# A change to a kernel

A Trainium2 kernel in Tile. Each change is traced through the code before it is run; then its result is given, and at the end why.

## The inputs

From the reference program:

~~~python
D_MODEL = 2048
BATCH = 1
SEQ = 256
DEPTH = 1
CTX_LEN = 256
GRID_W = 64
MIX_WIDTH = D_MODEL
N_MIXERS = 4
GROUP_W = MIX_WIDTH // N_MIXERS
S5_CH = 16
S5_GROUPS = GROUP_W // S5_CH
S5_STATE = 64
S5_DT_MIN = 1e-3
S5_DT_MAX = 1e-1
SG_HEADS = 4
SG_HEAD_DIM = GROUP_W // SG_HEADS
SG_CHUNK = 128
POOL_WINDOWS = (2, 4, 8, 16)
POOL_DIM = GROUP_W // len(POOL_WINDOWS)
M2_HEAD_DIM = 64
M2_HEADS = GROUP_W // M2_HEAD_DIM
M2_STATE = 128
M2_GROUPS = 2
M2_CONV = 4
M2_PAD = (M2_CONV // 2, M2_CONV - 1 - M2_CONV // 2)
M2_CHUNK = 128
M2_XBC = GROUP_W + 2 * M2_GROUPS * M2_STATE
M2_DT_MIN = 1e-3
M2_DT_MAX = 1e-1
IN_SIZES = (GROUP_W, GROUP_W, GROUP_W, GROUP_W, GROUP_W, M2_XBC, 2 * M2_HEADS)
IN_WIDTH = 5 * GROUP_W + M2_XBC + 2 * M2_HEADS
FFN_HIDDEN = ((8 * D_MODEL // 3 + 255) // 256) * 256
FFN_CONV = 3
DEEPNORM_ALPHA = (2 * DEPTH) ** 0.25
DEEPNORM_BETA = (8 * DEPTH) ** -0.25
LN_EPS = 1e-5
RMS_EPS = 1e-5
_first_inputs = setup_inputs
~~~

The reference program's inputs, by name, type and shape:

~~~text
x: float32 [1, 256, 2048]
c: float32 [1, 2048]
ctx: float32 [1, 256, 2048]
c_ctx: float32 [2048]
w_ada: float32 [1, 2048, 12288]
b_ada: float32 [1, 12288]
w_in: float32 [1, 2048, 3600]
w_out: float32 [1, 2048, 2048]
ln1_g: float32 [1, 2048]
ln1_b: float32 [1, 2048]
ln2_g: float32 [1, 2048]
ln2_b: float32 [1, 2048]
s5_a_re: float32 [1, 2, 32, 64]
s5_a_im: float32 [1, 2, 32, 64]
s5_b_re: float32 [1, 2, 32, 64, 16]
s5_b_im: float32 [1, 2, 32, 64, 16]
s5_c_re: float32 [1, 2, 32, 16, 64]
s5_c_im: float32 [1, 2, 32, 16, 64]
s5_log_step: float32 [1, 2, 32]
s5_d: float32 [1, 512]
s5_glu_w: float32 [1, 512, 512]
s5_glu_b: float32 [1, 512]
sg_ln_g: float32 [1, 512]
sg_ln_b: float32 [1, 512]
sg_w: float32 [1, 4, 128, 128]
sg_b: float32 [1, 4, 128]
pool_w: float32 [1, 4, 128, 128]
pool_b: float32 [1, 512]
pool_scale: float32 [1, 512]
m2_conv_w: float32 [1, 4, 1024]
m2_conv_b: float32 [1, 1024]
m2_dt_bias: float32 [1, 2, 8]
m2_a_log: float32 [1, 2, 8]
m2_d: float32 [1, 8]
m2_norm_w: float32 [1, 512]
ffn_w_up: float32 [1, 2048, 11264]
ffn_conv_w: float32 [1, 3, 3, 5632]
ffn_conv_b: float32 [1, 5632]
ffn_w_down: float32 [1, 5632, 2048]
~~~

## The kernel

This version passes the check below. Parts that the changes do not touch are left out, as marked.

~~~python
import math
from contextlib import ExitStack
import numpy as np
import concourse.bass as bass
import concourse.tile as tile
from concourse import mybir
F32 = mybir.dt.float32
F32R = mybir.dt.float32r
I32 = mybir.dt.int32
AF = mybir.ActivationFunctionType
ALU = mybir.AluOpType
P = 128
D = 2048
T = 256
KT = D // P
F = 5632
FT = F // P
ALPHA = 2.0 ** 0.25
LN_EPS = 1e-5
RMS_EPS = 1e-5
G5 = 32
Q = 8
NCH = T // Q
C_ADA = 0
C_LN = 96
C_GLUB = 160
C_PB = 164
C_PS = 168
C_CB = 172
C_CW = 180
C_DC = 212
C_NW = 216
C_FW = 220
C_FB = C_FW + 9 * FT
C_SD = C_FB + FT
NCOL = C_SD + G5
W2_ORDER = [22, 23, 24, 25, 26, 27, 16, 17, 18, 19, 4, 5, 6, 7]
def prep(i):
# ... lines 39 to 44 left out
    wa = np.asarray(i["w_ada"])[0].reshape(KT, P, 6, D)
    wa01 = wa[:, :, :2].reshape(8, 2, P, 2, 4, 8, 2, 32).transpose(5, 0, 2, 1, 4, 3, 6, 7).reshape(8, 8, P, 1024)
    wa24 = wa[:, :, 2:5].reshape(KT, P, 3, 2, 1024).transpose(2, 0, 3, 1, 4)
    wa5 = wa[:, :, 5].reshape(KT, P, 2, 2, KT, 32).transpose(2, 0, 1, 4, 3, 5).reshape(2, KT, P, 1024)
    wi = np.asarray(i["w_in"])[0]
    w1 = pm(np.concatenate([wi[:, :512], wi[:, 2560:2816]], 1))
    wt = pm(wi[:, :3584]).reshape(2, 8, P, 28, P).transpose(3, 0, 2, 1, 4).reshape(28, 2, P, 1024)
    w2 = wt[W2_ORDER]
# ... lines 53 to 58 left out
    def cols(a):
        a = np.asarray(a).reshape(-1, P)
        return a.T
    parts = [pcol(b) for b in np.asarray(i["b_ada"]).reshape(6, D)]
    parts += [pcol(i[n]) for n in ("ln1_g", "ln1_b", "ln2_g", "ln2_b")]
# ... lines 64 to 89 left out
        s = t[:, None]
        m = ((s >= lo) & (s <= hi)).astype(np.float32) / (hi - lo + 1).astype(np.float32)
        m = m - (s == t).astype(np.float32)
        band[:, :, g] = m.reshape(2, P, T)
    band = np.stack([band[0, :, :, :136], band[1, :, :, 120:]], 1).reshape(P, 1088)
    sel = np.repeat(np.eye(8, dtype=np.float32), 64, axis=1)
    out = dict(xT=xT, cT=c, wa01=wa01, wa24=wa24, wa5=wa5, w1=w1, w2=w2, w3=w3, wdt=wdt, wo=wo, wu=wu, wd=wd, pc=pc, s5p=s5p, s5b=s5b,
               s5c=s5c, glu=glu, sgw=sgw, plw=plw, r16=r16, rsg=rsg, cst=cst, band=band, sel=sel)
    return {n: f(a) for n, a in out.items()}
def build(tc, A, out, dbg=None):
    nc = tc.nc
    es = ExitStack()
    V, S, PE, GP, SY = nc.vector, nc.scalar, nc.tensor, nc.gpsimd, nc.sync
    def dump(name, ap):
        if dbg and name in dbg:
            SY.dma_start(out=dbg[name], in_=ap)
    base = es.enter_context(tc.tile_pool(name="base", bufs=1))
    wp = es.enter_context(tc.tile_pool(name="wp", bufs=2))
    psg = es.enter_context(tc.tile_pool(name="psg", bufs=1, space=bass.MemoryType.PSUM))
    dr = es.enter_context(tc.tile_pool(name="dr", bufs=1, space=bass.MemoryType.DRAM))
    lnp = es.enter_context(tc.tile_pool(name="lnp", bufs=1))
    mx = ExitStack()
    M = mx.enter_context(tc.tile_pool(name="M", bufs=1))
    psx = {}
    def banks(main, side_):
        if psx:
            psx["es"].close()
        psx["es"] = ExitStack()
        psx["pool"] = psx["es"].enter_context(tc.tile_pool(name="ps", bufs=1, space=bass.MemoryType.PSUM))
        psx["n"] = dict(main=main, side=side_)
    def bank(name="bank", tag="main"):
        if tag == "pg":
            return psg.tile([P, 512], F32, tag="pg", name=name)
        return psx["pool"].tile([P, 512], F32, tag=tag, name=name, bufs=psx["n"][tag])
    banks(6, 1)
    raws = [(wp, "raw", RAW_BUFS)] * RAW_BUFS
    lpos = [0]
    def load(src, n=1024):
        r = raws[lpos[0] % len(raws)]
        lpos[0] += 1
        t = r[0].tile([P, 1024], F32, tag=r[1], name="raw", bufs=r[2]) if isinstance(r, tuple) else r
        SY.dma_start(out=t[:, :n], in_=src)
        return t
    rings = [[(wp, "wh", W_BUFS, 512)], [(wp, "wl", W_BUFS, 512)]]
    rpos = [0, 0]
    def wtile(n):
        r = rings[n]
        pool, tag, bufs, w = r[rpos[n] % len(r)]
        rpos[n] += 1
        return pool.tile([P, w], F32R, tag=tag, name="wh" if n == 0 else "wl", bufs=bufs)
    def split(src, n=512):
        h, l = wtile(0), wtile(1)
        S.copy(h[:, :n], src)
        V.tensor_sub(out=l[:, :n], in0=src, in1=h[:, :n])
        return h, l
    def pieces(raw, n=1024):
        for o in range(0, n, 512):
            w = min(512, n - o)
            h, l = split(raw[:, o:o + w], w)
            yield o, w, h, l
    def mm3(pt, wh, wl, x, first, last):
        chained(PE.matmul(pt.rearrange("p (n t) -> p n t", n=2), lhsT=wh, rhs=x, start=first, stop=False, skip_group_check=True))
        chained(PE.matmul(pt[:, :T], lhsT=wl, rhs=x[:, 0], start=False, stop=last, skip_group_check=True))
    def both(pt, t):
        S.copy(t, pt[:, T:2 * T])
        tt(t, pt[:, :T], t, AD)
        return t
    def ts(o, i, a, op0, b=None, op1=None):
        if b is None:
            V.tensor_scalar(out=o, in0=i, scalar1=a, scalar2=None, op0=op0)
        else:
            V.tensor_scalar(out=o, in0=i, scalar1=a, scalar2=b, op0=op0, op1=op1)
    def tt(o, a, b, op):
        V.tensor_tensor(out=o, in0=a, in1=b, op=op)
    def stt(o, a, s, b, op0, op1):
        V.scalar_tensor_tensor(out=o, in0=a, scalar=s, in1=b, op0=op0, op1=op1)
    seq = [None]
    def chained(made):
        ins = made.ins
        if seq[0] is not None:
            tc.add_manual_dep(ins, seq[0].name, mybir.DependencyInfo(mybir.DependencyClass.NoSync, mybir.DependencyReason.DATA),
                              reason="order of the products")
        seq[0] = ins
    MU, AD, SU = ALU.mult, ALU.add, ALU.subtract
    lo, hi = slice(0, 64), slice(64, 128)
    ready = set()
    state = dict(credit=0.0, spent=0.0, need=None, done=False)
    def pump(us):
        state["credit"] += us
        while not state["done"] and state["spent"] < state["credit"]:
            if state["need"] is not None and state["need"] not in ready:
                state["spent"] = max(state["spent"], state["credit"] - LAG)
                return
            r = next(side, None)
            if r is None:
                state["done"] = True
            elif isinstance(r, str):
                state["need"] = r
            else:
                state["spent"] += r
    def drain_side():
        pump(1e9)
        assert state["done"], state["need"]
    cst = base.tile([P, 6, P], F32, name="cst")
    pc = base.tile([P, NCOL], F32, name="pc")
    cT = base.tile([P, KT, 2], F32, name="cT")
    sc = base.tile([P, KT, 32], F32, name="sc")
    SY.dma_start(out=cT, in_=A["cT"])
    V.memset(sc, 0.0)
    S.activation(out=sc[:, :, 0:2], in_=cT, func=AF.Silu)
    ident, UI, LI, US, LS, ones = (cst[:, n, :] for n in range(6))
    b1p = base.tile([P, KT], F32, name="b1p")
    mc = base.tile([P, KT, 4], F32, name="mc")
    mm = base.tile([P, 4, KT], F32, name="mm")
    eps = base.tile([P, 2], F32, name="eps")
    V.memset(eps[:, 0:1], LN_EPS)
    V.memset(eps[:, 1:2], RMS_EPS)
    XL = base.tile([P, 2, KT, T], F32R, name="XL")
    shapes = {"xa": [P, 2, 12, T], "xb": [P, 2, 4, T]}
    def ctx_tiles(dtype, name):
        return [base.tile(shapes[t], dtype, tag=t, name=name + t) for t in ("xa", "xb")]
    xc = ctx_tiles(F32R, "c")
    XC = lambda n, k: xc[0][:, n, k] if k < 12 else xc[1][:, n, k - 12]
    mix2 = lambda k: G_["mix"][0][:, :, k] if k < 12 else G_["mix"][1][:, :, k - 12]
    mix = lambda n, k: G_["mix"][0][:, n, k] if k < 12 else G_["mix"][1][:, n, k - 12]
    tab = M.tile([P, 54, G5], F32, tag="tab", name="tab")
    bb = M.tile([P, 2, G5, 16], F32, tag="P4", name="bb")
    C5 = M.tile([P, 2, G5, 16], F32, tag="P5", name="C5")
    pw = M.tile([P, 2, 2, 8, G5], F32, tag="pw", name="pw")
    dtr = M.tile([P, 4, 16], F32, name="dtr")
    Z = M.tile([P, 4096], F32, name="Z")
    def zs(n, shape=None):
        a = Z[:, n * 1024:(n + 1) * 1024]
        if shape is None:
            return a
        names = " ".join("abcd"[:len(shape)])
        return a.rearrange(f"p ({names}) -> p {names}", **dict(zip("abcd", shape)))
    xbc = []
    G_ = {}
    def conv1d(n, pt, ns):
        o = xbc[n]
        pv = pt[:, :ns * T].rearrange("p (s t) -> p s t", s=ns)
        wc = lambda k: pc[:, C_CW + k * 8 + n:C_CW + k * 8 + n + 1]
        S.activation(out=o, in_=pv, func=AF.Identity, scale=wc(2), bias=pc[:, C_CB + n:C_CB + n + 1])
        for k, sh in ((0, 2), (1, 1)):
            stt(o[:, :, sh:], pv[:, :, :T - sh], wc(k), o[:, :, sh:], MU, AD)
        stt(o[:, :, :T - 1], pv[:, :, 1:], wc(3), o[:, :, :T - 1], MU, AD)
        S.activation(out=o, in_=o, func=AF.Silu)
    tabn = [0]
    def tb(n=1):
        s = tab[:, tabn[0]:tabn[0] + n, :]
        tabn[0] += n
        return s[:, 0, :] if n == 1 else s
    def cmul(o_r, o_i, ar_, ai_, br_, bi_, t0, t1):
        tt(t0, ar_, br_, MU)
        tt(t1, ai_, bi_, MU)
        tt(o_r, t0, t1, SU)
        tt(t0, ar_, bi_, MU)
        tt(t1, ai_, br_, MU)
        tt(o_i, t0, t1, AD)
    MAGIC = 12582912.0
    def side_gen():
# ... lines 252 to 254 left out
        Braw = zs(3, (2, G5, 16))
        SY.dma_start(out=cst, in_=A["cst"].rearrange("p (n j) -> p n j", n=6))
        SY.dma_start(out=Braw, in_=A["s5b"].rearrange("p (c g h) -> p c g h", c=2, g=G5))
        SY.dma_start(out=C5, in_=A["s5c"].rearrange("p (c g h) -> p c g h", c=2, g=G5))
        w0, w1_, w2_, w3_, w4_ = tb(), tb(), tb(), tb(), tb()
        def exp_parts(v):
# ... lines 261 to 273 left out
            ts(s_.bitcast(I32), t_.bitcast(I32), 23, ALU.logical_shift_left)
            return q_, s_
        step, er, em1 = tb(), tb(), tb()
        q_, s_ = exp_parts(lstep)
# ... lines 278 to 338 left out
        tu = M.tile([P, 2048], F32, tag="U", name="tu")
        tq = tu[:, 0:1024].rearrange("p (c g h) -> p c g h", c=2, g=G5)
        def gb(a):
            return a.unsqueeze(2).to_broadcast([P, G5, 16])
        cmul(bb[:, 0], bb[:, 1], gb(fr), gb(fi), Braw[:, 0], Braw[:, 1], tq[:, 0], tq[:, 1])
        yield 3.6
# ... lines 345 to 350 left out
        def bt(a, n):
            return a.unsqueeze(1).to_broadcast([P, n, G5])
        sq_r, sq_i = [ar], [ai]
        for d in range(8):
# ... lines 355 to 358 left out
        yield 4.0
        for d in (1, 2):
            n = 2 ** d
            cmul(pn_r[:, n:2 * n, :], pn_i[:, n:2 * n, :], pn_r[:, 0:n, :], pn_i[:, 0:n, :], bt(sq_r[d], n),
                 bt(sq_i[d], n), t8[:, 0, 0:n], t8[:, 1, 0:n])
        pwx, pwo = pw[:, 0], pw[:, 1]
        for c_, src in enumerate((pn_r, pn_i)):
            V.tensor_copy(out=pwx[lo, c_], in_=src[lo, ::-1, :])
            V.tensor_copy(out=pwx[hi, c_], in_=src[hi])
        cmul(t8[:, 0], t8[:, 1], bt(ar, 8), bt(ai, 8), pn_r, pn_i,
             tu[:, 1536:1792].rearrange("p (t g) -> p t g", t=8), tu[:, 1792:2048].rearrange("p (t g) -> p t g", t=8))
        for c_ in range(2):
            V.tensor_copy(out=pwo[lo, c_], in_=t8[lo, c_])
            V.tensor_copy(out=pwo[hi, c_], in_=t8[hi, c_, ::-1, :])
        yield 5.0
        xb = M.tile([P, 3584], F32, tag="XB", name="xb")
        Cbd = xb[:, 0:2048].rearrange("p (c g d h) -> p c g d h", c=2, g=G5, d=2)
        V.memset(xb[:, 0:2048], 0.0)
        for d_, rows in enumerate((lo, hi)):
            V.tensor_copy(out=Cbd[rows, 0, :, d_], in_=C5[rows, 0])
            ts(Cbd[rows, 1, :, d_], C5[rows, 1], -1.0, MU)
        yield 4.0
        K5 = M.tile([P, 2, G5, 16], F32, tag="K5", name="K5")
        tmp = zs(2, (2, 4, 8, 16))
        half = base.tile([P, 4, 2, 4, P], F32, tag="dT", name="half")
        Xm = xb[:, 2048:3072].rearrange("p (c g q h) -> p c g q h", c=2, g=4, q=8)
        mis = []
        sh = [P, 4, 8, 16]
        for e in range(8):
            g = slice(4 * e, 4 * e + 4)
            mi = half[:, e - 4] if e >= 4 else M.tile([P, 2, 4, P], F32, tag=f"q{e}", name="mi")
            mis.append(mi)
            pr, pi = (pwx[:, c_, :, g].rearrange("p q g -> p g q").unsqueeze(3).to_broadcast(sh) for c_ in range(2))
            br, bi = (bb[:, c_, g, :].unsqueeze(2).to_broadcast(sh) for c_ in range(2))
            cmul(Xm[:, 0], Xm[:, 1], pr, pi, br, bi, tmp[:, 0], tmp[:, 1])
            for c_ in range(2):
                pt = bank("tr", "side")
                for n in range(4):
                    PE.transpose(pt[:, n * P:(n + 1) * P], Xm[:, c_, n].rearrange("p q h -> p (q h)"), ident)
                S.copy(mi[:, c_], pt.rearrange("p (g m) -> p g m", g=4))
            pk = bank("pk", "side")
            for c_ in range(2):
                for n in range(4):
                    PE.matmul(pk[32 * n:32 * n + 32, 0:P], lhsT=Cbd[:, c_, 4 * e + n].rearrange("p d h -> p (d h)"),
                              rhs=Xm[:, c_, n].rearrange("p q h -> p (q h)"), start=(c_ == 0), stop=(c_ == 1))
            kt_ = xb[:, 3072 + (e % 2) * P:3072 + (e % 2) * P + P]
            S.copy(kt_, pk[:, 0:P])
            pk = bank("pk", "side")
            PE.transpose(pk[:, 0:P], kt_, ident)
            S.copy(K5[:, :, g], pk[:, :P].rearrange("p (g d h) -> p d g h", g=4, d=2))
            yield 3.6
        yield "u"
        U = M.tile([P, G5, 64], F32, tag="U", name="U")
        for q in range(8):
            (GP, SY, (GP, SY)[q % 2])[BR].dma_start(out=U[q * 16:(q + 1) * 16], in_=G_["dU"].rearrange("(g h) q c -> h q g c", h=16)[:, q])
        Sth = [Z[:, n * 2048:n * 2048 + 2048].rearrange("p (c g k) -> p c g k", c=2, g=16) for n in range(2)]
        for e in range(8):
            g = slice(4 * (e % 4), 4 * (e % 4) + 4)
            St = Sth[e // 4]
            pS = bank("pS", "side")
            for c_ in range(2):
                for n in range(4):
                    PE.matmul(pS[:, (c_ * 4 + n) * 64:(c_ * 4 + n) * 64 + 64], lhsT=mis[e][:, c_, n],
                              rhs=U[:, 4 * e + n], start=True, stop=True)
            pv = pS.rearrange("p (c g s) -> p c g s", c=2, g=4)
            S.copy(St[lo, :, g], pv[lo])
# ... lines 425 to 428 left out
        wk = base.tile([P, 4096], F32, tag="dT", name="wk")
        def scan_level(src, dst, d, g0, n):
            sh = [P, 2, 16, n]
            A_r, A_i = (a_[:, g0:g0 + 16].unsqueeze(1).unsqueeze(3).to_broadcast(sh)
                        for a_ in (sq_r[3 + d], sq_i[3 + d]))
            t0 = wk[:, 0:32 * n].rearrange("p (c g k) -> p c g k", c=2, g=16)
            t1 = wk[:, 1024:1024 + 32 * n].rearrange("p (c g k) -> p c g k", c=2, g=16)
            tt(t0, src, A_r, MU)
            tt(t1, src, A_i, MU)
            tt(dst, dst, t0, AD)
            tt(dst[:, 0], dst[:, 0], t1[:, 1], SU)
            tt(dst[:, 1], dst[:, 1], t1[:, 0], AD)
        for g0 in (0, 16):
# ... lines 442 to 446 left out
            for d in range(4, -1, -1):
                w = 2 ** d
                scan_level(Sg[:, :, :, 31:63:2 * w], Sg[:, :, :, 31 + w:63 + (1 if w == 1 else 0):2 * w], d, g0,
                           16 // w)
                yield 0.3 + 2.2 / w
# ... lines 452 to 460 left out
        zz = M.tile([P, 512], F32, tag="P4", name="zz")
# ... lines 462 to 470 left out
        py = None
        yc = None
        for e in range(8):
            g = slice(4 * e, 4 * e + 4)
            mo = wk[:, 1024 * (e % 2):1024 * (e % 2) + 1024].rearrange("p (c g q h) -> p c g q h", c=2, g=4, q=8)
            tmp = M.tile([P, 2, 4, 8, 16], F32, tag="K5", name="tmp") if e == 0 else tmp
# ... lines 477 to 485 left out
            if e % 4 == 0:
                py = bank("py", "side")
            for n in range(4):
                gg = 4 * e + n
                o = py[32 * n:32 * n + 32, (e % 4) * P:(e % 4) * P + P]
                PE.matmul(o, lhsT=U[:, gg, 32:64], rhs=Tm[:, :, gg, :], start=True, stop=False)
            for c_ in range(2):
                for n in range(4):
# ... lines 494 to 496 left out
            if e % 4 == 3:
                yc = zs(3, (2, 512))
                S.copy(yc[:, e // 4], py)
                pyt = bank("pyt", "side")
                for n in range(4):
                    PE.transpose(pyt[:, n * P:(n + 1) * P], yc[:, e // 4, n * P:(n + 1) * P], ident)
# ... lines 503 to 506 left out
        dY = dr.tile([512, 8, NCH], F32, name="dY")
# ... lines 508 to 511 left out
        wk2 = base.tile([P, 4096], F32, tag="dT", name="wk2")
# ... lines 513 to 518 left out
        vals = M.tile([P, 4, T], F32, tag="P5", name="vals")
        nval = [0, 0]
        def val_tile(w=0):
            nval[w] += 1
            return vals[:, 2 * w + nval[w] % 2]
        def mix_put(k, val):
            S.copy(mix(0, k), val)
            V.tensor_sub(out=mix(1, k), in0=val, in1=mix(0, k))
            dump(f"mix{k}", val)
        r16 = M.tile([P, 32], F32, name="r16")
        GP.dma_start(out=r16, in_=A["r16"].partition_broadcast(P))
        tab2 = M.tile([P, 27, 64], F32, tag="tab", name="tab2")
        tab3 = tab2[:, 14:27].rearrange("p a b -> p (a b)")
        x0, e0, s0, s2, dt, dA, an = (tab2[:, n] for n in range(7))
        b4 = lambda a: a.unsqueeze(1).to_broadcast([P, 4, 16])
# ... lines 534 to 571 left out
        Btk = M.tile([P, 4, 256], F32, tag="K5", name="Btk")
# ... lines 573 to 583 left out
        hsb = base.tile(shapes["xb"], F32, tag="xb", name="hsb")
        hs, h2 = (hsb[:, n].rearrange("p (d g) t -> p d g t", d=2) for n in range(2))
        xde = M.tile([P, 4, 512], F32, tag="U", name="xde")
# ... lines 587 to 611 left out
        yT = M.tile([P, 4, T], F32, tag="P4", name="yT")
        cumr = vals[:, 0]
        GP.dma_start(out=sel[0:8], in_=A["sel"])
        for c_ in range(2):
            tok = slice(c_ * P, (c_ + 1) * P)
            dAm = M.tile([P, 16, P], F32, tag="U", name="dAm")
# ... lines 618 to 621 left out
            E = zs(1, (8, P))
# ... lines 623 to 629 left out
            G = tab3[:, 0:512].rearrange("p (d g i) -> p d g i", d=2, g=2)
            pt = bank("G", "side")
            for g in range(2):
                PE.matmul(pt[:, g * P:(g + 1) * P], lhsT=xbc[4 + g][:, 0, tok], rhs=xbc[6 + g][:, 0, tok],
                          start=True, stop=True)
            for d_, msk in enumerate((UI, LI)):
                tt(G[:, d_], pt[:, :256].rearrange("p (g i) -> p g i", g=2),
# ... lines 637 to 641 left out
            yield 2.0
            pcm = bank("pcm", "side")
            PE.matmul(pcm[0:8, 0:P], lhsT=dA[:, c_ * 16:c_ * 16 + 8], rhs=UI, start=True, stop=True)
            PE.matmul(pcm[0:8, P:2 * P], lhsT=dA[:, c_ * 16 + 8:c_ * 16 + 16], rhs=LI, start=True, stop=True)
            S.copy(cumr[0:8], pcm[0:8, 0:2 * P])
            yps = bank("yps", "side")
            for hh in range(2):
                Wt = M.tile([P, 2, 4, P], F32, tag="K5", name="Wt")
# ... lines 650 to 658 left out
            for d_ in range(2):
                hsrc = hs if d_ == c_ else h2
                pe_, pi_ = bank("pe", "side"), bank("pi", "side")
                for n in range(4):
                    o = slice(n * P, (n + 1) * P)
                    PE.matmul(pe_[:, o], lhsT=sel[0:8, o], rhs=cumr[0:8, d_ * P:(d_ + 1) * P], start=True, stop=True)
                    PE.matmul(pi_[:, o], lhsT=hsrc[:, d_, n // 2, (n % 2) * P:(n % 2) * P + P],
                              rhs=xbc[6 + n // 2][:, 0, tok], start=True, stop=True)
                ec = M.tile([P, 512], F32, tag="pw", name="ec")
                S.activation(out=ec, in_=pe_, func=AF.Exp)
                tt(ec, ec, pi_, MU)
                ev = ec.rearrange("p (n i) -> p n i", n=4)
                if d_ == 0:
                    V.tensor_copy(out=yT[:, :, tok], in_=ev)
                else:
                    tt(yT[:, :, tok], yT[:, :, tok], ev, AD)
                yield 1.0
# ... lines 676 to 681 left out
        glu = M.tile([P, 2048], F32, tag="U", name="glu")
# ... lines 683 to 686 left out
        for n in range(4):
            pt = bank("glu", "side")
            for k in range(4):
                PE.matmul(pt[:, :T], lhsT=glu[:, k * 512 + n * P:k * 512 + n * P + P], rhs=z5[:, k], start=(k == 0), stop=(k == 3))
# ... lines 691 to 700 left out
        for g in range(2):
            sq = vals[:, 2:4]
            tt(sq, yT[:, 2 * g:2 * g + 2], yT[:, 2 * g:2 * g + 2], MU)
            pt = bank("rms", "side")
            tt(sq[:, 0], sq[:, 0], sq[:, 1], AD)
            PE.matmul(pt[:, :T], lhsT=ones, rhs=sq[:, 0], start=True, stop=True)
            rr = tab3[:, 512:768]
            S.activation(out=rr, in_=pt[:, :T], func=AF.Sqrt, scale=1.0 / 256, bias=eps[:, 1:2])
# ... lines 709 to 717 left out
        st6 = M.tile([P, 2, 4, 6], F32, name="st6")
        mv = M.tile([P, 2, 4, 2], F32, name="mv")
# ... lines 720 to 723 left out
        rs = M.tile([P, 2, 4], F32, name="rs")
# ... lines 725 to 734 left out
        for h in range(4):
            pt = bank("sg", "side")
            for c_ in range(2):
                PE.matmul(pt[:, c_ * P:(c_ + 1) * P], lhsT=vv[:, c_, h * P:(h + 1) * P],
                          rhs=sgw[:, h * P:(h + 1) * P], start=True, stop=True)
            vh = vv[:, :, h * P:(h + 1) * P]
            tt(vh, pt[:, :T].rearrange("p (c i) -> p c i", c=2),
# ... lines 742 to 744 left out
        pp = G_["pp"]
        for w in range(4):
            pt = bank("pl", "side")
            for s in range(2):
                c0, c1 = (0, 136) if s == 0 else (120, T)
                PE.matmul(pt[:, c0:c1], lhsT=pp[:, s, w * P:(w + 1) * P],
                          rhs=band[:, (4 * s + w) * 136:(4 * s + w + 1) * 136], start=(s == 0), stop=(s == 1),
                          skip_group_check=True)
            pd = val_tile(1)
            S.copy(pd, pt[:, :T])
            pt = bank("pl2", "side")
            PE.matmul(pt[:, :T], lhsT=plw[:, w * P:(w + 1) * P], rhs=pd, start=True, stop=True)
            val = val_tile()
            ts(val, pt[:, :T], pc[:, C_PB + w:C_PB + w + 1], AD, pc[:, C_PS + w:C_PS + w + 1], MU)
            mix_put(8 + w, val)
            yield 1.0
    side = side_gen()
    NA = 6
    def gemv_in(kp):
        xm = zs(kp % 2, (2, 2, T))
        if kp > 0:
            SY.dma_start(out=xm.rearrange("p k s t -> p (k s t)"), in_=A["xT"][kp])
        else:
            pre = base.tile([P, 4, 1024], F32, tag="dT", name="pre")
        pg = bank("pg", "pg")
        for k2 in range(8):
            if kp == 0 and k2 >= RAW_BUFS:
                a = pre[:, k2 - RAW_BUFS]
                SY.dma_start(out=a, in_=A["wa01"][kp, k2])
            else:
                a = load(A["wa01"][kp, k2])
            if kp == 0 and k2 == 3:
                SY.dma_start(out=pc[:, 0:C_LN], in_=A["pc"][:, 0:C_LN])
                V.tensor_scalar_add(out=b1p, in0=pc[:, C_ADA + KT:C_ADA + 2 * KT], scalar1=1.0)
                SY.dma_start(out=xm.rearrange("p k s t -> p (k s t)"), in_=A["xT"][kp])
            if k2 == 7:
                ws = []
                wu_ = M.tile([P, 2, NA * P], F32, tag="U", name="w1") if kp > 1 else None
                for n in range(2):
                    w = M.tile([P, NA * P], F32, tag=f"q{2 + n}", name="w1") if kp < 2 else wu_[:, n]
                    SY.dma_start(out=w, in_=A["w1"][2 * kp + n])
                    ws.append(w)
            for kk in range(2):
                k = 2 * k2 + kk
                for j in range(4):
                    chained(PE.matmul(pg[32 * j:32 * j + 32, 0:P], lhsT=sc[:, k], rhs=a[:, kk * 512 + j * P:kk * 512 + (j + 1) * P],
                                           start=(k == 0), stop=(k == KT - 1)))
            yield None
        tr = lnp.tile([P, 4, 32], F32, tag="lsq", name="tr", bufs=2)
        V.transpose(out=tr.rearrange("p b r -> p (b r)"), in_=pg[:, 0:P])
        kt = slice(2 * kp, 2 * kp + 2)
        for m, b in ((0, pc[:, C_ADA:C_ADA + KT]), (1, b1p)):
            tt(mc[:, kt, 2 * m:2 * m + 2], tr[:, 2 * m:2 * m + 2, 0:2], b[:, kt].unsqueeze(2).to_broadcast([P, 2, 2]),
               AD)
        for n in range(2):
            k = 2 * kp + n
            for s in range(2):
                V.tensor_scalar(out=xm[:, n, s], in0=xm[:, n, s], scalar1=mc[:, k, 2 + s:3 + s],
                                scalar2=mc[:, k, s:s + 1], op0=MU, op1=AD)
            for s, (xh, xl) in enumerate(((XL[:, 0, k], XL[:, 1, k]), (XC(0, k), XC(1, k)))):
                S.copy(xh, xm[:, n, s])
                V.tensor_sub(out=xl, in0=xm[:, n, s], in1=xh)
        yield ws
    pA = [bank(f"pA{n}") for n in range(NA)]
    def mm_two(pt, wh, wl, c, k):
        for w, n in ((wh, 0), (wh, 1), (wl, 0)):
            for s, x in ((0, XL[:, n, k]), (1, XC(n, k))):
                chained(PE.matmul(pt[:, s * T:(s + 1) * T], lhsT=w[:, c], rhs=x,
                                       start=(k == 0 and n == 0 and s == 0 and w is wh),
                                       stop=(k == KT - 1 and w is wl and s == 1), skip_group_check=True))
    def first_mm(kp, ws):
        for n in range(2):
            for o, w, wh, wl in pieces(ws[n], NA * P):
                for m in range(w // P):
                    mm_two(pA[o // P + m], wh, wl, slice(m * P, (m + 1) * P), 2 * kp + n)
                    if m % 2 == 1:
                        yield
    g0 = gemv_in(0)
    for r in g0:
        ws = r
    SY.dma_start(out=pc[:, C_LN:], in_=A["pc"][:, C_LN:])
    for kp in range(8):
        g = gemv_in(kp + 1) if kp < 7 else iter(())
        f = first_mm(kp, ws)
        for n in range(4):
            next(g, None)
            next(g, None)
            next(f)
            pump(P1)
        for r in g:
            pass
        for _ in f:
            pump(P1)
        ws = r
    G_["dU"] = dr.tile([512, 8, 64], F32, name="dU")
    ut = zs(2, (2, 512))
    for n in range(4):
        u4 = ut[:, n % 2].rearrange("p (q s c) -> p q s c", q=8, s=2)
        src = pA[n].rearrange("p (s c q) -> p q s c", s=2, q=8)
        S.copy(u4[:, :, 0], src[:, :, 1])
        (S.copy if BC == 0 else V.tensor_copy)(u4[:, :, 1], src[:, :, 0])
        (GP, SY)[BW].dma_start(out=G_["dU"][n * P:(n + 1) * P], in_=ut[:, n % 2].rearrange("p (q c) -> p q c", q=8))
    ready.add("u")
    XB = M.tile([P, 3584], F32, tag="XB", name="XB")
    xbc += [XB[:, n * 512:(n + 1) * 512].rearrange("p (s t) -> p s t", s=2) for n in range(6)]
    xbc += [XB[:, 3072 + n * T:3072 + (n + 1) * T].rearrange("p (s t) -> p s t", s=1) for n in range(2)]
    for n in range(2):
        conv1d(n, pA[4 + n], 2)
    banks(NMAIN, 7 - NMAIN)
    def gemv(m):
        pg = bank("pg", "pg")
        for k in range(KT):
            a = [load(A["wa24"][m - 2, k, hf]) for hf in range(2)]
            for j in (2, 3, 0, 1):
                chained(PE.matmul(pg[32 * j:32 * j + 32], lhsT=sc[:, k], rhs=a[j // 2][:, (j % 2) * 512:(j % 2 + 1) * 512],
                                  start=(k == 0), stop=(k == KT - 1)))
            if k < KT - 1:
                yield
        for n in range(2):
            tr = lnp.tile([P, 8, 32], F32, tag="lsq", name="trb", bufs=2)
            V.transpose(out=tr.rearrange("p b r -> p (b r)"), in_=pg[:, n * 256:n * 256 + 256])
            o = C_ADA + m * KT + n * 8
            tt(mm[:, m - 2, n * 8:n * 8 + 8], tr[:, :, 0], pc[:, o:o + 8], AD)
        yield
    def gemvs(ms):
        for m in ms:
            yield from gemv(m)
    gm_it = gemvs((2, 3, 4))
    clk = [0.0, 0.0]
    def tick(us):
        clk[0] += us
        pump(us * RATIO)
        while clk[1] < clk[0]:
            clk[1] += GSTEP
            next(gm_it, None)
    def hp_pieces(src):
        with tc.high_priority(offset=HP):
            raw = load(src)
        g = pieces(raw)
        while True:
            with tc.high_priority(offset=HP):
                r = next(g, None)
            if r is None:
                return
            yield r
    def chan(pt, idx, ns):
        for hf in range(2):
            for o, w, wh, wl in hp_pieces(A["w2"][idx, hf]):
                with tc.high_priority(offset=HP):
                    for j in range(4):
                        k = hf * 8 + o // P + j
                        c = slice(j * P, (j + 1) * P)
                        if ns == 1:
                            mm3(pt, wh[:, c], wl[:, c], XL[:, :, k], k == 0, k == KT - 1)
                        else:
                            mm_two(pt, wh, wl, c, k)
                tick(1.3 * ns)
    for n in range(4):
        pt = bank()
        chan(pt, n, 2)
        conv1d(2 + n, pt, 2)
    rdt = load(A["wdt"], 256)
    dp = M.tile([P, 608], F32R, tag="P4", name="dp")
    dpk = dp[:, 0:512].rearrange("p (k c h) -> p k c h", k=KT, c=2)
# ... lines 909 to 913 left out
    for k in range(KT):
        for n in range(2):
            for s, x in ((0, XL[:, n, k]), (1, XC(n, k))):
                chained(PE.matmul(pdt[:, s * T:(s + 1) * T], lhsT=dp[:, k * 32:k * 32 + P], rhs=x,
                                       start=(k == 0 and n == 0 and s == 0), stop=(k == KT - 1 and n == 1 and s == 1),
                                       skip_group_check=True))
    pdt2 = bank("pdt2")
    for s in range(2):
        dts = lnp.tile([P, T], F32, tag="lsq", name="dts", bufs=2)
# ... lines 923 to 929 left out
    for n in range(2):
        pt = bank()
        chan(pt, 4 + n, 1)
        conv1d(6 + n, both(pt, lnp.tile([P, T], F32, tag="lsq", name="cs", bufs=2)), 1)
    G_["zT"] = M.tile([P, 4, T], F32, tag="q0", name="zT")
# ... lines 935 to 939 left out
    G_["vv"] = M.tile([P, 2, 512], F32, tag="q2", name="vv")
    G_["pp"] = M.tile([P, 2, 512], F32, tag="q3", name="pp")
    for m in range(2):
        pt = [bank() for _ in range(2)]
        for ch in range(8):
            for o, w, wh, wl in hp_pieces(A["w3"][m, ch]):
                k = ch * 2 + o // 512
                with tc.high_priority(offset=HP):
                    for h in range(2):
                        r = slice(h * P, (h + 1) * P)
                        chained(PE.matmul(pt[h], lhsT=XL[:, 0, k, r], rhs=wh, start=(k == 0), stop=False))
                        chained(PE.matmul(pt[h], lhsT=XL[:, 0, k, r], rhs=wl, start=False, stop=False))
                        chained(PE.matmul(pt[h], lhsT=XL[:, 1, k, r], rhs=wh, start=False, stop=(k == KT - 1)))
                tick(1.3)
        for h in range(2):
            if m == 0:
                S.activation(out=G_["vv"][:, h], in_=pt[h], func=AF.Gelu_apprx_tanh)
            else:
                S.copy(G_["pp"][:, h], pt[h])
        ready.add("vp"[m])
    uT = M.tile([P, 4, T], F32, tag="q1", name="uT")
# ... lines 961 to 971 left out
    dT = base.tile([P, KT, T], F32, tag="dT", name="dT")
    def ln_acc(ct, pt, msrc, res, a12, sh_):
        d = dT[:, ct]
        stt(d, pt[:, :T], msrc[:, ct:ct + 1], res, MU, AD)
        stt(d, pt[:, T:2 * T], msrc[:, ct:ct + 1], d, MU, AD)
        if ct == 0:
            p1 = bank("sh")
            PE.matmul(p1[:, :T], lhsT=ones, rhs=d, start=True, stop=True)
            S.activation(out=sh_, in_=p1[:, :T], func=AF.Copy, scale=1.0 / P)
            tt(d, d, sh_, SU)
            V.tensor_copy(out=a12[:, 0], in_=d)
            S.activation(out=a12[:, 1], in_=d, func=AF.Square)
            return None
        s2_ = lnp.tile([P, T], F32, tag="lsq", name="lsq", bufs=2)
        S.activation(out=s2_, in_=d, func=AF.Square)
        if ct < KT - 1:
            tt(a12[:, 0], a12[:, 0], d, AD)
            tt(a12[:, 1], a12[:, 1], s2_, AD)
        return s2_
    def ln_stats(a12, s2_):
        pt = bank("lst")
# ... lines 993 to 998 left out
        st = lnp.tile([P, 6], F32, tag="st", name="st", bufs=2)
# ... lines 1000 to 1010 left out
    def sqrt_table():
        o = lnp.tile([P, 1], F32, tag="st1", name="st1", bufs=2)
        tc.keep_in_program_order(S.activation(out=o, in_=eps[:, 0:1], func=AF.Sqrt))
    def b2(a):
        return a.unsqueeze(1).to_broadcast([P, 2, T])
    a12 = lnp.tile([P, 2, T], F32, name="a12")
    shf = lnp.tile([P, T], F32, name="shf")
# ... lines 1018 to 1053 left out
    fp = es.enter_context(tc.tile_pool(name="fp", bufs=2))
# ... lines 1055 to 1057 left out
    gm = lnp.tile([P, 4, KT], F32, name="gm")
# ... lines 1059 to 1074 left out
    gR = fp.tile([P, 2, FT - KT, T], F32R, name="gR", bufs=1)
    GR = FT - KT
# ... lines 1077 to 1081 left out
    for hf in range(2):
        wr = [load(A["wu"][idx, hf]) for idx in range(NUP)]
        for kk in range(8):
            k = 8 * hf + kk
# ... lines 1086 to 1088 left out
    HM = XL
# ... lines 1090 to 1092 left out
    def half_up(idx):
        pt = bank(name="pu")
        for hf in range(2):
            for o, w, wh, wl in pieces(load(A["wu"][idx, hf])):
                for j in range(4):
                    k = hf * 8 + o // P + j
                    c = slice(j * P, (j + 1) * P)
                    mm3(pt, wh[:, c], wl[:, c], HM[:, :, k], k == 0, k == KT - 1)
        return pt
    def gemv5():
        pg = bank("pg", "pg")
        for hf in range(2):
            acc = fp.tile([P, KT * 64], F32, tag="hm", name="acc", bufs=1)
            for k in range(KT):
                a = load(A["wa5"][hf, k])
                if k == 0:
                    ts(acc, a, sc[:, k, 0:1], MU)
                else:
                    stt(acc, a, sc[:, k, 0:1], acc, MU, AD)
                yield
            for n in range(KT):
                PE.matmul(pg[64 * hf:64 * hf + 64, n:n + 1], lhsT=acc[:, n * 64:n * 64 + 64],
                          rhs=ones[:, 0:1], start=True, stop=True)
            yield
        tt(mm[:, 3], pg[:, 0:KT], pc[:, C_ADA + 5 * KT:C_ADA + 6 * KT], AD)
    g5 = gemv5()
    for f in range(FT):
        if f >= G5S:
            next(g5, None)
        if f == GR - 2:
            raws[:] = [r for r in raws if isinstance(r, tuple)]
        if f == GR:
            G_["mix"] = ctx_tiles(F32R, "g")
        if 2 * f >= len(ups):
            ups.append(half_up(2 * f))
        pg = ups[2 * f] if 2 * f < NUP else both(ups[2 * f], lnp.tile([P, T], F32, tag="lsq", name="both", bufs=2))
        o = fp.tile([P, T], F32, tag="cv", name="cv")
        gv = pg[:, :T].rearrange("p (r w) -> p r w", r=4)
        ov = o.rearrange("p (r w) -> p r w", r=4)
        wc = lambda k: pc[:, C_FW + k * FT + f:C_FW + k * FT + f + 1]
        S.activation(out=o, in_=pg[:, :T], func=AF.Identity, scale=wc(4), bias=pc[:, C_FB + f:C_FB + f + 1])
        for ky in range(3):
            for kx in range(3):
                if ky == 1 and kx == 1:
                    continue
                dy, dx = ky - 1, kx - 1
# ... lines 1139 to 1142 left out
        S.activation(out=o, in_=o, func=AF.Gelu_apprx_tanh)
        if 2 * f + 1 >= len(ups):
            ups.append(half_up(2 * f + 1))
        pv = ups[2 * f + 1] if 2 * f + 1 < NUP else both(ups[2 * f + 1], lnp.tile([P, T], F32, tag="lsq", name="both", bufs=2))
# ... lines 1147 to 1149 left out
        if FT - KT <= f:
            ct = f - (FT - KT)
            tc.keep_in_program_order(
                S.activation(out=dT[:, ct], in_=dT[:, ct], func=AF.Identity, scale=gm[:, 2, ct:ct + 1],
                             bias=gm[:, 3, ct:ct + 1]))
    for _ in g5:
        pass
    b12 = lnp.tile([P, 2, T], F32, tag="a12", name="b12")
    shg = lnp.tile([P, T], F32, tag="shf", name="shg")
    for ct in range(KT):
        pt = bank(name="pdn")
        if ct > 0:
            tt(dT[:, ct], dT[:, ct], shg, SU)
        k = 0
        for s in range(0, FT, 8):
            m = min(8, FT - s)
            for o, w, wh, wl in pieces(load(A["wd"][ct, :, s * P:(s + m) * P], m * P), m * P):
                for j in range(4):
                    c = slice(j * P, (j + 1) * P)
                    mm3(pt, wh[:, c], wl[:, c], gT2(k), k == 0, k == FT - 1)
                    k += 1
        s2l = ln_acc(ct, pt, mm[:, 3], dT[:, ct], b12, shg)
        if ct == 0:
            sqrt_table()
    mean, rstd = ln_stats(b12, s2l)
    rm = fp.tile([P, 2, T], F32, tag="hm", name="rm", bufs=1)
    S.copy(rm[:, 0], mean)
    S.copy(rm[:, 1], rstd)
    def affine(eng, ct):
        d = dT[:, ct]
        if eng is S:
            S.activation(out=d, in_=d, func=AF.Identity, scale=lg(2)[:, ct:ct + 1], bias=lg(3)[:, ct:ct + 1])
        else:
            eng.tensor_scalar(out=d, in0=d, scalar1=lg(2)[:, ct:ct + 1], scalar2=lg(3)[:, ct:ct + 1], op0=MU, op1=AD)
    def store(c0, c1):
        SY.dma_start(out=out[:, c0 * T:c1 * T], in_=dT[:, c0:c1].rearrange("p c t -> p (c t)"))
    for ct in range(0, KT - NGP, 2):
        d = dT[:, ct:ct + 2]
        tt(d, d, b2(mean), SU)
        tt(d, d, b2(rstd), MU)
        for n in range(2):
            affine(V if ct + n in VAF else S, ct + n)
        store(ct, ct + 2)
    for ct in range(KT - NGP, KT):
        d = dT[:, ct]
        GP.tensor_tensor(out=d, in0=d, in1=rm[:, 0], op=SU)
        GP.tensor_tensor(out=d, in0=d, in1=rm[:, 1], op=MU)
        affine(S, ct)
        if (ct - KT + NGP) % 2 == 1:
            store(ct - 1, ct + 1)
    psx["es"].close()
    es.close()
QW = 2
QCT = 2
BW = 0
BR = 0
BC = 0
NGP = 4
VAF = (4, 7)
NSP = 2
G5S = 4
NWO = 2
RAW_BUFS = 5
W_BUFS = 4
RATIO = 1.0
GSTEP = 5.0
P1 = 2.2
HP = 0
NMAIN = 3
NUP = 2
LAG = 4.0
def kernel(**inputs):
    import concourse.bacc as _bacc
    from concourse.bass_utils import run_bass_kernel_spmd as _run
    nc = _bacc.Bacc("TRN2", target_bir_lowering=False, num_devices=1)
    arrays, A = {}, {}
    for name, a in prep(inputs).items():
        arrays[f"in_{name}"] = a
        A[name] = nc.dram_tensor(f"in_{name}", a.shape, mybir.dt.from_np(a.dtype), kind="ExternalInput").ap()
    out = nc.dram_tensor("out_0", (P, KT * T), F32, kind="ExternalOutput").ap()
    with tile.TileContext(nc, schedule_with_timeline_sim=True) as tc:
        build(tc, A, out)
    r = _run(nc, [arrays], core_ids=[0])
    got = np.asarray(r.results[0]["out_0"])
    return np.ascontiguousarray(got.reshape(4, 32, KT, T).transpose(3, 0, 2, 1).reshape(1, T, D))
~~~

## The check

Each version is built for the chip and then run in the instruction-level simulator with its race detector on. The run must end, and the outputs must be finite and agree with the reference within bounds. A version can fail by a data race, a semaphore race, a deadlock, NaN or inf, wrong values, a read of memory that it has not written, or a refusal by the build. The simulator fills memory that was never written with NaN and refuses most reads of bytes that still belong to an earlier tile. Tile gives a tile its slot at its first write; tiles of one tag take their slots in the order in which the code first writes them, while other ready work may be reordered; a deadlock over slots is found when the kernel is built. The race detector takes semaphore waits and drains, with what follows from them, as order. Queue order serves between TensorE's matmuls and transposes, except in the row-tile case below; on another engine it does not order a compute instruction's write after an earlier compute instruction's read, whatever the distance. It also counts as data races, when nothing orders them, two engines on one PSUM bank and 32-partition quadrant, reads included; two matmuls from different row tiles of one tiling mode into one bank and quadrant; and two Pool instructions in which different Q7 cores both read or both write the same 16 partitions, the cores being counted from each operand's start partition. A wait on an engine's compute instruction covers its earlier compute instructions. Most reads of SBUF or PSUM bytes last written under another tensor's name are refused, padding included.

## Change 1, to the kernel above

~~~diff
--- before.py
+++ after.py
@@ -111,17 +111,13 @@
     mx = ExitStack()
     M = mx.enter_context(tc.tile_pool(name="M", bufs=1))
     psx = {}
-    def banks(main, side_):
-        if psx:
-            psx["es"].close()
-        psx["es"] = ExitStack()
-        psx["pool"] = psx["es"].enter_context(tc.tile_pool(name="ps", bufs=1, space=bass.MemoryType.PSUM))
-        psx["n"] = dict(main=main, side=side_)
+    psx["es"] = ExitStack()
+    psx["pool"] = psx["es"].enter_context(tc.tile_pool(name="ps", bufs=1, space=bass.MemoryType.PSUM))
+    psx["n"] = dict(main=NMAIN, side=7 - NMAIN)
     def bank(name="bank", tag="main"):
         if tag == "pg":
             return psg.tile([P, 512], F32, tag="pg", name=name)
         return psx["pool"].tile([P, 512], F32, tag=tag, name=name, bufs=psx["n"][tag])
-    banks(6, 1)
     raws = [(wp, "raw", RAW_BUFS)] * RAW_BUFS
     lpos = [0]
     def load(src, n=1024):
@@ -380,12 +376,15 @@
         yield 4.0
         K5 = M.tile([P, 2, G5, 16], F32, tag="K5", name="K5")
         tmp = zs(2, (2, 4, 8, 16))
-        half = base.tile([P, 4, 2, 4, P], F32, tag="dT", name="half")
+        half = None
         Xm = xb[:, 2048:3072].rearrange("p (c g q h) -> p c g q h", c=2, g=4, q=8)
         mis = []
         sh = [P, 4, 8, 16]
         for e in range(8):
             g = slice(4 * e, 4 * e + 4)
+            if e == 4:
+                raws[:] = [r for r in raws if isinstance(r, tuple)]
+                half = base.tile([P, 4, 2, 4, P], F32, tag="dT", name="half")
             mi = half[:, e - 4] if e >= 4 else M.tile([P, 2, 4, P], F32, tag=f"q{e}", name="mi")
             mis.append(mi)
             pr, pi = (pwx[:, c_, :, g].rearrange("p q g -> p g q").unsqueeze(3).to_broadcast(sh) for c_ in range(2))
@@ -766,22 +765,19 @@
             SY.dma_start(out=xm.rearrange("p k s t -> p (k s t)"), in_=A["xT"][kp])
         else:
             pre = base.tile([P, 4, 1024], F32, tag="dT", name="pre")
+            raws.extend(pre[:, n] for n in range(4))
         pg = bank("pg", "pg")
         for k2 in range(8):
-            if kp == 0 and k2 >= RAW_BUFS:
-                a = pre[:, k2 - RAW_BUFS]
-                SY.dma_start(out=a, in_=A["wa01"][kp, k2])
-            else:
-                a = load(A["wa01"][kp, k2])
+            a = load(A["wa01"][kp, k2])
             if kp == 0 and k2 == 3:
                 SY.dma_start(out=pc[:, 0:C_LN], in_=A["pc"][:, 0:C_LN])
                 V.tensor_scalar_add(out=b1p, in0=pc[:, C_ADA + KT:C_ADA + 2 * KT], scalar1=1.0)
                 SY.dma_start(out=xm.rearrange("p k s t -> p (k s t)"), in_=A["xT"][kp])
             if k2 == 7:
                 ws = []
-                wu_ = M.tile([P, 2, NA * P], F32, tag="U", name="w1") if kp > 1 else None
+                wu_ = M.tile([P, 2, NA * P], F32, tag="U", name="w1") if kp > 2 else None
                 for n in range(2):
-                    w = M.tile([P, NA * P], F32, tag=f"q{2 + n}", name="w1") if kp < 2 else wu_[:, n]
+                    w = M.tile([P, NA * P], F32, tag=f"q{(2, 0, 2)[kp] + n}", name="w1") if kp < 3 else wu_[:, n]
                     SY.dma_start(out=w, in_=A["w1"][2 * kp + n])
                     ws.append(w)
             for kk in range(2):
@@ -790,6 +786,10 @@
                     chained(PE.matmul(pg[32 * j:32 * j + 32, 0:P], lhsT=sc[:, k], rhs=a[:, kk * 512 + j * P:kk * 512 + (j + 1) * P],
                                            start=(k == 0), stop=(k == KT - 1)))
             yield None
+        with tc.high_priority(offset=FIRST):
+            streams(kp, xm, pg)
+        yield ws
+    def streams(kp, xm, pg):
         tr = lnp.tile([P, 4, 32], F32, tag="lsq", name="tr", bufs=2)
         V.transpose(out=tr.rearrange("p b r -> p (b r)"), in_=pg[:, 0:P])
         kt = slice(2 * kp, 2 * kp + 2)
@@ -804,8 +804,7 @@
             for s, (xh, xl) in enumerate(((XL[:, 0, k], XL[:, 1, k]), (XC(0, k), XC(1, k)))):
                 S.copy(xh, xm[:, n, s])
                 V.tensor_sub(out=xl, in0=xm[:, n, s], in1=xh)
-        yield ws
-    pA = [bank(f"pA{n}") for n in range(NA)]
+    pA = [bank(f"pA{n}", "main" if n < NMAIN else "side") for n in range(NA)]
     def mm_two(pt, wh, wl, c, k):
         for w, n in ((wh, 0), (wh, 1), (wl, 0)):
             for s, x in ((0, XL[:, n, k]), (1, XC(n, k))):
@@ -814,7 +813,13 @@
                                        stop=(k == KT - 1 and w is wl and s == 1), skip_group_check=True))
     def first_mm(kp, ws):
         for n in range(2):
-            for o, w, wh, wl in pieces(ws[n], NA * P):
+            it = pieces(ws[n], NA * P)
+            while True:
+                with tc.high_priority(offset=FIRST):
+                    r = next(it, None)
+                if r is None:
+                    break
+                o, w, wh, wl = r
                 for m in range(w // P):
                     mm_two(pA[o // P + m], wh, wl, slice(m * P, (m + 1) * P), 2 * kp + n)
                     if m % 2 == 1:
@@ -830,11 +835,11 @@
             next(g, None)
             next(g, None)
             next(f)
-            pump(P1)
+            pump(P1[kp > 2])
         for r in g:
             pass
         for _ in f:
-            pump(P1)
+            pump(P1[kp > 2])
         ws = r
     G_["dU"] = dr.tile([512, 8, 64], F32, name="dU")
     ut = zs(2, (2, 512))
@@ -850,7 +855,6 @@
     xbc += [XB[:, 3072 + n * T:3072 + (n + 1) * T].rearrange("p (s t) -> p s t", s=1) for n in range(2)]
     for n in range(2):
         conv1d(n, pA[4 + n], 2)
-    banks(NMAIN, 7 - NMAIN)
     def gemv(m):
         pg = bank("pg", "pg")
         for k in range(KT):
@@ -1213,7 +1217,8 @@
 W_BUFS = 4
 RATIO = 1.0
 GSTEP = 5.0
-P1 = 2.2
+P1 = (1.8, 0.95)
+FIRST = 400
 HP = 0
 NMAIN = 3
 NUP = 2
~~~

### Trace

1. The diff, in order.
- `banks` goes. One PSUM pool `ps` is opened with main=3 and side=4 (NMAIN=3); `psg` keeps its one bank.
- `half` (base, tag `dT`) is created at e == 4 instead of before the loop, and `raws` is first filtered back to tuples.
- `raws` gains four views `pre[:, n]` of the `dT` tile; `gemv_in(0)` takes all its buffers through `load`.
- `w1` tags: kp 0 on q2,q3; kp 1 on q0,q1; kp 2 on q2,q3; kp 3 to 7 on `U`.
- The tail of `gemv_in` moves into `streams`, under high priority.
- `pA[0..2]` use tag main, `pA[3..5]` tag side.
- `first_mm` draws its pieces under high priority.
- `P1` becomes (1.8, 0.95), indexed by `kp > 2`; the second `banks` call goes; `FIRST = 400` is added.

2. PSUM total. 3 + 4 + 1 = 8 tiles of [P, 512] F32, which is 2048 bytes each. The Trainium skill's PSUM page gives 8 banks of 2 KiB per partition, so the fit is exact. Every tag is named with its bufs, and `psx["n"]` has both keys. The printed end still closes `psx["es"]` before `es`.

3. Does the side generator starve for a bank in phase one? Tag side has 4 slots. `first_mm(0)` first writes pA3 in its second advance, pA4 and pA5 in its third. They stay until the `dU` copies and `conv1d`, so one slot remains for `tr`, `tr`, `pk`, `pk`. Each of those is evacuated by `S.copy` before the next needs a slot, as with side=1 formerly. Could a side tile be written before pA4 in code order? The third pump has credit 5.4 at most, and the first side bank needs spent of at least 3.6 + 4.0 + 5.0 + 4.0 = 16.6. The first-write order is pA3, pA4, pA5, tr. This closes.

4. Does the evacuation of one side tile depend on something after pA? For e=0, `S.copy(mi[:, c_], ...)` needs q0, which waits for kp 1's `w1` on q0. That is read by splits of `first_mm(1)`, which needs pA banks already held. It waits but forms no cycle.

5. The q tags need care, because `mis[e]` live until the `pS` matmuls, which need `U`, which needs `pA[0]` to `pA[3]` complete. A `w1` coded after `mis[2]` on q2 would close a cycle. `gemv_in(2)` reaches k2 == 7 in the loop of kp=1, n=3, since two advances are made per n. Pumps so far: 6 + 3 = 9, credit 16.2. The e=2 body is reached only at spent of at least 16.6 + 7.2 = 23.8 plus unseen yields. So `w1` of kp 2 comes first and `mi` e=2 second. For q3 the margin is larger. For q0 and q1, `gemv_in(1)` writes them after 3 pumps, credit 5.4, against 16.6. Both orders are safe whatever the hidden yields are, since those only add.

6. Tag `U`. kp 3's `w1` is coded after 6 + 6 + 3 = 15 pumps, credit 27. `tu` may be before, around or after it, as hidden yields decide. If before, `w1` waits for Vector work that depends on no pA. If after, `tu` waits for a `w1` released by the splits of its kp. Overlap leaves `w1` waiting on `tu` operations on Vector, which need no later `w1`; ready work may be reordered. The printed lines give no cycle. The `[P, 2, 768]` `w1` takes 6144 bytes, less than `tu` at 8192 on the same tag. Each q tile takes 4096 bytes, more than `w1`'s 3072. There is no growth.

7. The `pre` views. `raws` has 5 tuples and 4 APs. kp 0: loads 0 to 4 go to raw, 5 to 7 to pre 0, 1, 2. kp 1: load 8 goes to pre 3, loads 9 to 13 to raw, 14 and 15 to pre 0 and 1. A reload of pre 0 follows the matmuls that read the old bytes; Tile tracks that write after read and puts a semaphore there, so the DMA queue's order is not relied on. `load` with an AP takes the `else r` arm and slices `t[:, :n]` of [P, 1024]. The consumer `a[:, kk * 512 + ...]` reads up to column 1023, all written.

8. Does `half` overlap a live `pre`? Both have tag `dT` with one slot. At e == 4 `raws` is filtered before `half` exists, so no later load names `pre`. Is a pre view still held by a caller? In `gemv_in` the matmuls on `a` are all coded before `yield None`, and pump runs between advances; the same holds in `gemv`. In phase one first pieces come from `ws`, not `load`. `half`'s first copy therefore waits for finished gemv matmuls only. The modulo with `len(raws)` = 5 afterwards stays in range.

9. Could e == 4 slip to the `chan` phase, where `hp_pieces` holds a raw across `tick`? Phase one has 6 pumps per kp (3 yields for each of two n). Credit is 18 × 1.8 + 30 × 0.95 = 60.9. The e == 4 body needs 16.6 + 14.4 = 31.0 plus the hidden yields, so those must stay under about 29.9. The yields in the left-out lines between 252 and 358 are not guessed. Even then the held raw would keep `pre` alive through its second split, whose inputs do not come from `half`; a wait results, and no printed dependency returns.

10. The `xb`/`XB` pair. `conv1d(0, pA[4])` writes XB after the loop, and the e loop must release `xb`. The last e body needs 41.8 plus hidden against 60.9. If bodies were left over, they would need one side slot, which step 3 leaves free while pA4 and pA5 are held. No pA result feeds them, so XB only waits.

11. High priority. `streams` reads `pg` after its 64 matmuls by data dependency and writes `tr`, `mc`, XL and XC before `first_mm` reads them. Priority changes readiness order, not edges. `wh`/`wl` tiles keep code order in their tags, and `chained` holds the product order. `streams` is a closure called after its definition; `P1[kp > 2]` indexes a tuple with a bool; `FIRST` is a module name set before `kernel` runs.

12. Accumulation bits. pA in side banks: the k=0, s=0 matmul starts and clears the bank's bits, so s=1 without start overwrites on clear bits, as the PSUM page describes. pA3 to pA5 share their banks with no other live tile. Transposes go to the fourth slot. After release, `pS` and the other side tiles start their own groups behind Tile's release wait, so no two engines meet on one bank unordered.

13. Removal of the mid-kernel `banks`. The closing of the old pool is replaced by per-tile release: `chan`'s three main banks wait for the `dU` reads of pA0 to pA2, side tiles for the reads of pA3 to pA5. No printed line calls `banks` any more.

14. Weighing. The riskiest access is `half` written over `pre`, closed by filtering `raws` before its creation and by the `dT` slot release. The nearest danger of a cycle, q2 for kp 2, is closed by 16.2 against 23.8. What remains is the unseen yield total. The forecast is that the version passes.

Verdict before the run: it passes the check (chance of passing: 82 in 100).

### Result

The version passed the check. It also gave the right result on a Trainium2 chip.

## Why change 1 passed

A near version deadlocked:

~~~text
DeadlockException: Deadlock detected!
Tile raw_4858 (needed by I-4859, InstDMACopy from kernel.py::133) is waiting for a slot of tag 'q0' of pool 'M' (bufs=1); all of that tag's slots are held by zT_3108.
Tile raw_4872 (needed by I-4873, InstDMACopy from kernel.py::133) is waiting for a slot of tag 'q2' of pool 'M' (bufs=1); all of that tag's slots are held by vv_3469.
Tile pi_4011 (needed by I-4013, InstMatmult from kernel.py::670) is waiting for a slot of tag 'b3' of pool 'ps' (bufs=1); all of that tag's slots are held by yps_3931.
[cut]
~~~

From that version to this one:

~~~diff
--- before.py
+++ after.py
@@ -114,15 +114,9 @@
     psx["es"] = ExitStack()
     psx["pool"] = psx["es"].enter_context(tc.tile_pool(name="ps", bufs=1, space=bass.MemoryType.PSUM))
-    def banks(main, side_):
-        psx["ring"] = dict(main=main, side=side_)
-        psx["pos"] = dict(main=0, side=0)
+    psx["n"] = dict(main=NMAIN, side=7 - NMAIN)
     def bank(name="bank", tag="main"):
         if tag == "pg":
             return psg.tile([P, 512], F32, tag="pg", name=name)
-        r = psx["ring"][tag]
-        b = r[psx["pos"][tag] % len(r)]
-        psx["pos"][tag] += 1
-        return psx["pool"].tile([P, 512], F32, tag=f"b{b}", name=name, bufs=1)
-    banks((0, 1, 2, 3, 4, 5), (6,))
+        return psx["pool"].tile([P, 512], F32, tag=tag, name=name, bufs=psx["n"][tag])
     raws = [(wp, "raw", RAW_BUFS)] * RAW_BUFS
     lpos = [0]
@@ -811,5 +805,5 @@
                 S.copy(xh, xm[:, n, s])
                 V.tensor_sub(out=xl, in0=xm[:, n, s], in1=xh)
-    pA = [bank(f"pA{n}") for n in range(NA)]
+    pA = [bank(f"pA{n}", "main" if n < NMAIN else "side") for n in range(NA)]
     def mm_two(pt, wh, wl, c, k):
         for w, n in ((wh, 0), (wh, 1), (wl, 0)):
@@ -862,5 +856,4 @@
     for n in range(2):
         conv1d(n, pA[4 + n], 2)
-    banks((0, 1, 2), (6, 3, 4, 5))
     def gemv(m):
         pg = bank("pg", "pg")
@@ -1226,5 +1219,5 @@
 GSTEP = 5.0
 P1 = (1.8, 0.95)
-FIRST = 0
+FIRST = 400
 HP = 0
 NMAIN = 3
~~~

The delicate place is how a bank is chosen. `bank` asks for `tag=tag` with `bufs=psx["n"][tag]`, so a side tile takes any of four slots that is free. While `yps` is live, one pass of `for d_ in range(2)` needs only two more, `pe_` and `pi_`: `S.activation(out=ec, in_=pe_, func=AF.Exp)` lets the first go and `tt(ec, ec, pi_, MU)` the second.

The near version tied each tile to one bank: `tag=f"b{b}"`, `bufs=1`, in the ring `(6, 3, 4, 5)`. The message has `yps_3931` holding `b3` while `pi_4011` waits for `b3`. With no side bank taken in the left-out lines between, the count is yps b3, pe b4, pi b5, pe b6, pi b3: the second `pi_` comes round to the live tile. The last use of `yps` lies in left-out lines, likely after that loop and on the `yT` that the loop writes from `pi_`, so neither can move. The waits on `q0` and `q2`, held by `zT_3108` and `vv_3469`, are likely consequences, since their side readers come later.

The rule comes from the message and the check: a tag with `bufs=1` gives its slot only when its holder is released. Three main and four side banks plus `pg` fill the eight banks of the Trainium skill's PSUM page. Which differing line alone cures the deadlock was not run separately; the message points to the ring.

The trace in hindsight. The forecast was right. Steps 2, 3 and 13 carried it for the banks: eight tiles in eight banks, one side slot left beside pA3 to pA5, and release tile by tile. Steps 5, 7 and 8 closed the q tags and the `pre` views. The late phase, where `yps`, `pe_` and `pi_` share the four side slots, was not examined, so the reasons cover the near version's fault only in part. Steps 6, 9 and 10 rested on left-out lines for the hidden yields; the pass settles that no cycle arises on `U`, `dT` or `XB`.

To carry over. When PSUM tiles move between a shared tag with several slots and fixed per-bank tags, count the tiles first written during the longest-lived tile's life: a fixed ring returns to it by position even when other banks are free.
